# A change to a kernel

A Trainium2 kernel in raw Bass. Each change is traced through the code before it is run; then its result is given, and at the end why.

## The inputs

From the reference program:

~~~python
D_MODEL = 2048
BATCH = 1
SEQ = 256
DEPTH = 1
MIX_WIDTH = D_MODEL
POOL_WIDTH = MIX_WIDTH // 2
POOL_WINDOWS = (2, 4, 8, 16)
POOL_GROUP = POOL_WIDTH // len(POOL_WINDOWS)
ATTN_WIDTH = MIX_WIDTH - POOL_WIDTH
HEAD_DIM = 128
N_HEADS = ATTN_WIDTH // HEAD_DIM
DILATED_PATTERNS = ((128, 1), (512, 4), (2048, 16))
MAX_WINDOW = max(w for w, _ in DILATED_PATTERNS)
Q_BLOCK = 128
IN_WIDTH = POOL_WIDTH + 3 * ATTN_WIDTH
D_FF = 4 * D_MODEL
NORM_EPS = 1e-6
N_BRANCH = 4
BRANCH_WIDTH = 512
EPS = 1e-6
N_MOD = 6
DA_HEADS = 4
DA_QK_DIM = 64
DA_V_DIM = 128
N_BUCKETS = 32
MAX_DISTANCE = 128
ML_HEADS = 4
ML_DIM = 128
ML_CONV = 4
GLA_HEADS = 4
GLA_DK = 64
GLA_DV = 128
GLA_RANK = 16
GLA_TAU = 16.0
CHUNK = 64
S5_CH = 16
S5_GROUPS = BRANCH_WIDTH // S5_CH
S5_STATE = 64
FFN_HIDDEN = -(-(8 * D_MODEL) // (3 * 256)) * 256
DA_QK_W = DA_HEADS * 2 * DA_QK_DIM
DA_V_W = DA_HEADS * DA_V_DIM
ML_W = ML_HEADS * ML_DIM
GLA_K_W = GLA_HEADS * GLA_DK
GLA_V_W = GLA_HEADS * GLA_DV
def setup_inputs(seed=0):
    out = dict(first_inputs(seed))
    for name, value in second_inputs(seed + 1).items():
        if name != "x":
            out[name + "_2"] = value
    return out
def setup_inputs(seed=0):
    import zlib
    import numpy as np
    out = dict(_drawn_inputs(seed))
    spreads = {}
    factors = {'ada_b_2': 3.315,
     'norm_g_2': 7.569,
     'gla_ba_2': 6.012,
     's5_a_re_2': 64.0,
     's5_a_im_2': 64.0,
     's5_log_dt_2': 64.0,
     's5_b_re_2': 64.0,
     's5_b_im_2': 64.0,
     's5_c_re_2': 64.0,
     's5_c_im_2': 64.0,
     's5_glu_b_2': 64.0,
     'b_gate_2': 36.443,
     'rel_bias_2': 7.784}
    for name, (base, spread) in spreads.items():
        noise = np.random.default_rng([zlib.crc32(name.encode()), seed]).standard_normal(out[name].shape)
        drawn = base * np.exp(spread * noise) if base else spread * noise
        out[name] = __import__('jax').numpy.asarray(drawn.astype(out[name].dtype))
    for name, factor in factors.items():
        out[name] = (out[name] * factor).astype(out[name].dtype)
    return out
~~~

## The kernel

This version passes the check below. Parts that the changes do not touch are left out, as marked.

~~~python
from contextlib import ExitStack
import numpy as np
import concourse.bass as bass
from concourse import mybir
F32 = mybir.dt.float32
F32R = mybir.dt.float32r
ALU = mybir.AluOpType
ACT = mybir.ActivationFunctionType
AX_X = mybir.AxisListType.X
P = 128
S = 256
D = 2048
KT = D // P
# ... lines 14 to 18 left out
FT = COLS // P
# ... lines 20 to 35 left out
HEADS = 8
# ... lines 37 to 62 left out
ADA_COLS = 768
ADA_F = ADA_COLS // P
ADA_GROUPS = 6 * D // ADA_COLS
ADA_RING = 4
ADA_ACC, ADA_SLOTS = 56, 59
G_IN, G_OUT, G_MLP, G_IN2, G_GATE, G_OUT2 = 0, 2, 4, 12, 13, 15
# ... lines 69 to 77 left out
for _n, _w in (("ident", P), ("dist", CW), ("count", CW), ("causal", P), ("levels", len(GLA_LEVELS) * P),
# ... lines 79 to 96 left out
VEC_COLS = (len(VEC_GROUPS) - 1) * P + VEC_ROWS[-1]
# ... lines 98 to 104 left out
def s5_columns(inputs):
# ... lines 106 to 109 left out
    steps = np.repeat(np.reshape(inputs["s5_log_dt_2"], (16, 2)).T, S5_STATE, axis=0)
    return np.ascontiguousarray(np.concatenate(b + c + [steps], axis=1))
def shape_constants():
    c = {n: np.zeros((P, w), np.float32) for n, (_, w) in CONST.items()}
    c["ident"][:] = np.eye(P)
# ... lines 115 to 126 left out
    for g, w in enumerate(POOL_WINDOWS):
        c["poolfix"][:, g * POOL_PAD:(g + 1) * POOL_PAD] = 1.0 / np.minimum(np.arange(POOL_PAD) + 1, w)
    for ii in range(4):
        for g in range(8):
            c["s5b"][:, ii * 8 + g] = (g == 2 * ii + np.arange(P) // S5_STATE)
    for g in range(8):
        c["s5c"][:, g] = np.arange(P) // S5_CH == g
    for h in range(BR_HEADS):
        c["rowsel"][h, h * P:(h + 1) * P] = 1.0
    n = S - 1 - np.arange(384)
    exact = N_BUCKETS // 2
    large = exact + (np.log(np.maximum(n, 1) / exact) / np.log(MAX_DISTANCE / exact) * (N_BUCKETS - exact)).astype(int)
    bucket = np.where(n < exact, n, np.minimum(large, N_BUCKETS - 1))
    for i in range(384):
        if n[i] >= 0:
            c["rowsel"][64 + bucket[i], i] = 1.0
        else:
            c["rowsel"][64 + N_BUCKETS, i] = NEG
    return np.concatenate([c[n] for n in CONST], axis=1)
SEMS = """const_in gain_turned gain_ready vec_in tokens_in small_in x_turned cs_ready lam_sums lam_exps
bias_rows_ready bias_psum bias_copied bias_in hi_ready lo_ready unit_done drained0 drained1 sq_ready sum_ready
var_ready std_ready normed hop_hi hop_ready tok_sums tok_var tok_guess inv_psum xT_ready gain_rows wide_in mix_read
pool_w_in pooled pool_psum pool_ready a_scores a_masked a_negmax a_exp a_probs a_probsT_psum a_probsT
a_out_psum a_out hid_sq hid_turned hid_hi hid_ready ada_used mod_psum mod_ready small_w_in gates_ready d_scores
d_masked d_negmax d_exp d_probs d_probsT_psum d_probsT d_out_psum d_out branch_ready hn_sq hn_sum
hn_var hn_std m_conv m_silu m_absz m_log m_rows m_bc m_BT m_qk m_A m_E m_S m_ST_psum m_ST m_out_psum
m_out m_sig g_z_psum g_z g_absz g_log g_arg g_exp g_qk g_att_psum g_att_read g_att g_x_copied
g_out_psum g_out g_sig s_dt s_trig s_sin s_pow s_table s_pad s_turned s_BT s_bu_psum s_bu s_x s_cpad s_cturned s_CT
s_y_psum s_y s_z s_glu_psum s_glu x_normed x_parked x_back op_hi sig_free merged_hi merged_ready res_ready stored
act_chain dve_chain pool_chain scratch_out rows_ready inverse_ready cleared""".split()
def two_blocks(nc, a, consts, columns, x_by_dim, s5_in, out):
    ctx = ExitStack()
    def sb(name, shape, dt=F32):
        return ctx.enter_context(nc.sbuf_tensor(name, shape, dt))
    sem = {n: ctx.enter_context(nc.semaphore(n)) for n in SEMS}
    x_in = [ctx.enter_context(nc.semaphore(f"x_in{i}")) for i in range(4)]
    raw_landed = [ctx.enter_context(nc.semaphore(f"raw_landed{i}")) for i in range(RAW)]
    ada_landed = [ctx.enter_context(nc.semaphore(f"ada_landed{i}")) for i in range(ADA_RING)]
    drained = [sem["drained0"], sem["drained1"]]
    const = sb("const", [P, CONST_COLS])
    vecs = sb("vecs", [P, VEC_COLS])
    x = sb("x", [P, KT, S])
    hop_hi = sb("hop_hi_part", [P, KT, S], F32R)
    hop_lo = sb("hop_lo_part", [P, KT, S], F32R)
    hid_hi = sb("hid_hi_part", [P, 2, FT, S], F32R)
    hid_lo = sb("hid_lo_part", [P, 2, FT, S], F32R)
    w_raw = sb("w_raw", [P, RAW, UK, COLS])
    w_hi = sb("w_hi", [P, LEAD, UK, COLS], F32R)
    w_lo = sb("w_lo", [P, LEAD, UK, COLS], F32R)
    NT = 72
    arena = sb("arena", [P, NT, S])
    ones = sb("ones", [P, P])
# ... lines 179 to 184 stand in the diff
    sums = sb("token_sums", [P, 6, TT, 4])
    tok_var, tok_guess, tok_inv = (sb(n, [P, 6 * TT]) for n in ("tok_var", "tok_guess", "tok_inv"))
    st = sb("st", [P, 2, 16])
    lam = arena[:, 52, :].rearrange("p (a b) -> p a b", a=4)
    lam_prod = arena[:, 53, 0:2 * DA_DIM].rearrange("p (a b) -> p a b", a=2)
    lam_s = sb("lam_s", [P, 8])
    bias_all = sb("bias_table", [P, BR_HEADS])
    BROWS = slice(64, 64 + N_BUCKETS + 1)
    bias_table = bias_all[BROWS, :]
    gate_b = sb("gate_b", [BR_HEADS, 2])
    row_store = sb("row_store", [P, 2, S])
    gate_rows = row_store[0:BR_HEADS]
    gla_a, wa2 = (row_store[64:64 + GLA_RANK, i, :] for i in range(2))
    BT = sb("BT", [P, TT, BR_HEADS])
    s5b = [sb(n, [P, 16, S5_CH]) for n in ("s5b_re", "s5b_im")]
    s5c = [sb(n, [P, 4, S5_STATE]) for n in ("s5c_re", "s5c_im")]
    s5v = sb("s5v", [P, 16, 16])
    s5pow = [std[:, i * P:(i + 1) * P].rearrange("p (l i) -> p l i", l=8) for i in range(2)]
    gain_scratch = nc.dram_tensor("gain_scratch", [2, D], F32, kind="Internal")
    x_scratch = nc.dram_tensor("x_scratch", [P, KT, S], F32, kind="Internal")
    bias_scratch = nc.dram_tensor("bias_scratch", [BR_HEADS, P, 384], F32, kind="Internal")
    PS = [ctx.enter_context(nc.psum_tensor(f"ps{i}", [P, 512], F32)) for i in range(8)]
# ... lines 207 to 210 left out
    def vec(name, i=0, n=1):
        g, r, k = VEC[name]
        return vecs[:, g * P + r + i:g * P + r + i + n]
# ... lines 214 to 217 left out
    ident = C("ident")
# ... lines 219 to 227 left out
    def span(t, off, n):
        return arena[:, :, :].rearrange("p a b -> p (a b)")[:, t * S + off:t * S + off + n]
# ... lines 230 to 257 left out
    def _(sp):
# ... lines 259 to 264 left out
        def load(R, j, src, cond=True):
# ... lines 266 to 268 left out
        def ada(slots, j, g, col):
            for i, u in enumerate(slots):
                if u + ADA_AHEAD == j:
                    k = i % KT
                    more = (g if isinstance(g, int) else 1) + i // KT > 0 or k >= ADA_RING
                    if more:
                        sp.wait_ge(sem["ada_used"], (g + i // KT) * KT + (k - ADA_RING + 1))
# ... lines 276 to 280 left out
        sp.dma_start(vecs[:], columns).then_inc(sem["vec_in"], 16)
# ... lines 282 to 285 left out
        for g in range(2):
            for j in range(4 * UA):
                if g == 0 and j < RAW:
                    continue
                ada(ADA_ONE if g else ADA_FIRST, j, G_IN + g, ada_cols(G_IN + g))
# ... lines 291 to 302 left out
        with sp.Fori(0, MLP_SUPER // 2 - 1) as i:
# ... lines 304 to 306 left out
            for j in range(4 * UA):
                par, u = j // (2 * UA), j % (2 * UA)
                ada(ADA_ONE, j, i + G_MLP, lambda _: bass.ds(ada_col, ADA_COLS))
                if u < UA:
                    load(R_MLP + 1 + 4 * i, j, w_up[u, :, :, bass.ds(cols[par], COLS)])
                else:
                    n, k = (u - UA) // UB, (u - UA) % UB
                    load(R_MLP + 1 + 4 * i, j, w_down[bass.ds(rows[UB * par + k], 1), :, :, n * COLS:(n + 1) * COLS]
# ... lines 315 to 323 left out
        for c in range(12):
            for q in range(UA):
                ada(ADA_ONE, UA * c + q, G_IN2, ada_cols(G_IN2))
                if c == 3:
                    sp.wait_ge(sem["lo_ready"], (R_IN2 + 3) * 8 + q - RAW + 1)
                    for at, col in ((0, COL_GATES), (32, COL_GATES + BR_HEADS)):
                        sp.dma_start(w_raw[:, q % RAW, :, at:at + BR_HEADS],
                                     w_in2[q, :, :, col:col + BR_HEADS]).then_inc(sem["small_w_in"], 16)
# ... lines 332 to 350 left out
        with sp.Fori(0, FFN_SUPER - 1) as c:
# ... lines 352 to 354 left out
            for q in range(2 * UA):
                load(R_FFN + 2 + 3 * c, q, w_ffn_in[q % UA, :, :, bass.ds(ca if q < UA else cg, COLS)])
            for n in range(4):
                for k in range(UB):
                    load(R_FFN + 2 + 3 * c, 2 * UA + UB * n + k,
                         w_ffn_out[bass.ds(rows[k], 1), :, :, n * COLS:(n + 1) * COLS].rearrange("a p k n -> (a p) k n"))
# ... lines 361 to 369 left out
    def _(pe):
        def mm(o, w, r, start=True, stop=True):
            return nc.tensor.matmul(o, w, r, start=start, stop=stop, skip_group_check=True)
        def unit(R, j, s, hi, lo, k0, first, last, ftiles=FT):
            pe.wait_ge(sem["lo_ready"], R * 8 + (j + 1))
            slot = j % LEAD
            for f in range(ftiles):
                o = SETS[s][f // 2][:, (f % 2) * S:(f % 2 + 1) * S]
                cols = slice(f * P, (f + 1) * P)
                for k in range(UK):
                    mm(o, w_hi[:, slot, k, cols], hi[:, k0 + k], start=first and k == 0 and f % 2 == 0, stop=False)
                    mm(o, w_hi[:, slot, k, cols], lo[:, k0 + k], start=False, stop=False)
                    m = mm(o, w_lo[:, slot, k, cols], hi[:, k0 + k], start=False, stop=last and k == UK - 1)
            m.then_inc(sem["unit_done"], 1)
        def early_unit(j, s, last):
# ... lines 385 to 388 left out
            for f in range(FT):
                o, cols = place(f)
                for k in range(UK):
                    mm(o, w_hi[:, slot, k, cols], hop_hi[:, UK * j + k], start=j == 0 and k == 0 and f % 2 == 0, stop=False)
                    mm(o, w_hi[:, slot, k, cols], hop_lo[:, UK * j + k], start=False, stop=False)
            pe.wait_ge(sem["lo_ready"], R_IN * 8 + (j + 1))
            for f in range(FT):
                o, cols = place(f)
                for k in range(UK):
                    m = mm(o, w_lo[:, slot, k, cols], hop_hi[:, UK * j + k], start=False, stop=last and k == UK - 1)
            m.then_inc(sem["unit_done"], 1)
        def token_unit(R, j, s, hi, lo, k0, first, last):
            pe.wait_ge(sem["lo_ready"], R * 8 + (j + 1))
            slot = j % LEAD
            for k in range(UK):
                for t in range(TT):
                    o, rows = SETS[s][t][:], slice(t * P, (t + 1) * P)
                    mm(o, hi[:, k0 + k, rows], w_hi[:, slot, k, :], start=first and k == 0, stop=False)
                    mm(o, hi[:, k0 + k, rows], w_lo[:, slot, k, :], start=False, stop=False)
                    m = mm(o, lo[:, k0 + k, rows], w_hi[:, slot, k, :], start=False, stop=last and k == UK - 1)
            m.then_inc(sem["unit_done"], 1)
        def chunk(R, j0, H, s, hi=hop_hi, lo=hop_lo, nu=UA, ftiles=FT, ready=None, between=None):
# ... lines 411 to 417 left out
        def token_chunk(R, j0, H, s, hi=hop_hi, lo=hop_lo, nu=UA, ready=None, between=None):
# ... lines 419 to 425 left out
        def norm_sum(n, groups):
            sq = T(NORM_SQ[n], NORM_TILES[n])
            for g in groups:
                pe.wait_ge(sem["sq_ready"], 2 * (n - 1) + g + 1)
                for k in range(4 * g, 4 * g + 4):
                    m = mm(NORM_BANK, ones[:], sq[:, k], start=k == 0, stop=k == NORM_TILES[n] - 1)
# ... lines 432 to 434 left out
        def turn_chunk(n, c, src, banks):
            for f in range(FT):
                for t in range(TT):
                    m = nc.tensor.transpose(PS[banks[f // 2]][:, ((f % 2) * TT + t) * P:((f % 2) * TT + t + 1) * P],
                                            src[:, t, c * COLS + f * P:c * COLS + (f + 1) * P], ident)
            m.then_inc(sem["x_turned"], 1)
        def turn_hidden(src, m, sig, count):
            pe.wait_ge(sig, count)
            pe.wait_ge(sem["hid_ready"], m)
            for f in range(FT):
                for t in range(TT):
                    i = nc.tensor.transpose(PS[5 + f // 2][:, ((f % 2) * TT + t) * P:((f % 2) * TT + t + 1) * P],
                                            src[:, t, f * P:(f + 1) * P], ident)
            i.then_inc(sem["hid_turned"], 1)
        def scores(o, q, k):
            mm(o[:, 0:P], q[:, 0:P], k[:, 0:P])
            return mm(o[:, P:CW], q[:, P:S], k[:, 0:S])
        def turn_probs(o, p):
            for b in range(3):
                m = nc.tensor.transpose(o[:, b * P:(b + 1) * P], p[:, b * P:(b + 1) * P], ident)
            return m
        def weighted_values(o, v, pt):
            mm(o[:, 0:S], v[:, 0:P], pt[:, 0:S], stop=False)
            return mm(o[:, P:S], v[:, P:S], pt[:, S:CW], start=False)
# ... lines 459 to 468 stand in the diff
        def pool_product(groups, banks):
            pool_w = T(32, 8)
            pe.wait_ge(sem["pool_w_in"], 16)
            for g, bank in zip(groups, banks):
                pe.wait_ge(sem["pooled"], POOL_ORDER.index(g) + 1)
                for f in range(2):
                    for c in range(2):
                        m = mm(PS[bank][:, f * S:(f + 1) * S], pool_w[:, 2 * g + c, f * P:(f + 1) * P], T(2 * g + c),
                               start=c == 0 and f == 0, stop=c == 1)
                m.then_inc(sem["pool_psum"], 1)
        def first_mixer(u):
            if u == 14:
                pe.wait_ge(sem["inverse_ready"], 1)
                for t in range(TT):
                    m = mm(PS[4][:, t * P:(t + 1) * P], ones[:], span(46, t * P, P))
                m.then_inc(sem["inv_psum"], 1)
            if u == 17:
                pe.wait_ge(drained[0], H_IN + 2)
                pe.wait_ge(sem["const_in"], 16)
                pe.wait_ge(sem["bias_rows_ready"], 1)
                for h in range(BR_HEADS):
                    m = mm(PS[4 + h][:, 0:384], span(50, h * P, P)[BROWS, :], C("rowsel", n=384)[BROWS, :])
                m.then_inc(sem["bias_psum"], 1)
            for g in range(2):
                if u == (27, 57)[g]:
                    if g == 0:
# ... lines 495 to 501 stand in the diff
                        stored(p)
                    if h >= 1:
                        pe.wait_ge(sem["a_masked"], h)
                    scores(PS[4], T(8 + h), T(16 + h)).then_inc(sem["a_scores"], 1)
                if u == SCORES_AT[h] + TURN_LATER:
                    pe.wait_ge(sem["a_probs"], h + 1)
                    if h >= 1:
                        pe.wait_ge(sem["a_probsT"], h)
                    turn_probs(PS[6], span(46, CW * (h % 2), CW)).then_inc(sem["a_probsT_psum"], 1)
                if h < HEADS // 2 and u == SCORES_AT[h] + TURN_LATER + 1:
                    pe.wait_ge(sem["a_probsT"], h + 1)
                    if h == 0:
                        pe.wait_ge(sem["mod_ready"], G_IN + 1)
                    else:
                        pe.wait_ge(sem["a_out"], h)
                    weighted_values(PS[7], T(24 + h), span(49, CW * h, CW)).then_inc(sem["a_out_psum"], 1)
            if u == 57:
                pe.wait_ge(sem["a_masked"], HEADS)
                pool_product(POOL_ORDER[0:2], (4, 5))
            if u == 59:
                pe.wait_ge(sem["a_probsT"], HEADS)
                pe.wait_ge(sem["mod_ready"], G_IN + 2)
# ... lines 524 to 533 left out
            (token_chunk if IN_ORDER[p] >= 6 else chunk)(R_IN, UA * p, H_IN + p // 2, p % 2, between=first_mixer)
        def last_heads(u):
            if u in (1, 2):
                i = u - 1
                if i == 0:
                    stored(7)
                for h in range(2):
                    g = 2 * i + h
                    m = weighted_values(PS[(7, 5)[i]][:, h * S:(h + 1) * S], T(28 + g), span(49, CW * g, CW))
                m.then_inc(sem["a_out_psum"], 1)
            if u == 3:
                norm_sum(2, range(2))
            for c in range(3):
                if u == OUT_LAST[c] + 2:
                    pe.wait_ge(drained[c % 2], H_OUT + c // 2 + 2)
                    if c == 0:
                        pe.wait_ge(sem["a_out"], HEADS // 2 + 2)
                    else:
                        pe.wait_ge(sem["xT_ready"], TURNED[3] + c)
                    turn_chunk(3, c, x_tok, (5, 6))
            for g in range(2):
# ... lines 555 to 560 stand in the diff
                pe.wait_ge(drained[c % 2], H_OUT + c // 2 + 1)
            if c == 0:
                normed(2)(q)
            token_unit(R_OUT, j, c % 2, hop_hi, hop_lo, UK * q, q == 0, q == UA - 1)
            last_heads(j)
        def down(R, j0, H, s0, par, ready, between=None):
            pe.wait_ge(sem["hid_ready"], ready)
            for n in range(4):
                s = (s0 + n) % 2
                token_chunk(R, j0 + UB * n, H + (s0 + n) // 2, s, hid_hi[:, par], hid_lo[:, par], UB, between=between)
        def last_rows(q):
            if q == 3:
                pe.wait_ge(drained[1], H_MLP + 1)
                pe.wait_ge(sem["xT_ready"], TURNED[3] + 3)
                turn_chunk(3, 3, x_tok, (5, 6))
            normed(3)(q)
        def turn_at(at, m):
            def steps(u):
                if u == at:
                    turn_hidden(HID_TOK, m, sem["hid_sq"], m + 1)
            return steps
        token_chunk(R_MLP, 0, H_MLP, 0, ready=last_rows)
        with pe.Fori(0, MLP_SUPER // 2 - 1) as i:
            R, H = R_MLP + 1 + 4 * i, H_MLP + 5 * i
            def group_sum(u):
                if u == 26:
                    modulation((i + (G_MLP + 1)) * KT)
# ... lines 588 to 591 left out
        R, H = R_MLP + 29, H_MLP + 35
        token_chunk(R, 0, H, 1, between=turn_at(3, MLP_SUPER - 2))
        down(R, 8, H + 1, 0, 0, MLP_SUPER - 1, between=turn_at(11, MLP_SUPER - 1))
        def last_group(u):
            if u == 21:
                modulation((G_MLP + MLP_SUPER // 2) * KT)
# ... lines 598 to 603 left out
            turn_chunk(n, c, Y_TOK if n == 7 else SCALED_TOK, banks)
        def scaled_rows(n):
            def steps(q):
                if q in (0, 2, 4):
                    turn_scaled(n, q // 2 + 1)
                normed(n)(q)
            return steps
        pe.wait_ge(sem["hid_ready"], MLP_SUPER)
        pe.wait_ge(sem["mod_ready"], G_IN2)
        turn_scaled(5, 0)
        def turn_gain(bank):
            nc.tensor.transpose(PS[bank][:, 0:P], gains[:], ident).then_inc(sem["gain_turned"], 1)
        def gain_steps(u):
            if u == 12:
                pe.wait_ge(sem["gain_ready"], 1)
                pe.wait_ge(sem["xT_ready"], TURNED[5] + 4)
                turn_gain(4)
        for c in range(4):
            if c == 2:
                token_chunk(R_IN2, UA * c, H_IN2 + c // 2, c % 2, between=gain_steps)
# ... lines 624 to 630 stand in the diff
                if q == 0:
                    for c in range(2):
                        pe.wait_ge(drained[c], H_IN2 + 3 - c)
                    if h >= 1:
                        pe.wait_ge(sem["d_masked"], 2 * h)
                    else:
                        pe.wait_ge(sem["gain_rows"], 1)
                    for m in range(2):
                        scores(PS[4 + m], T(h)[64 * m:64 * m + 64], T(4 + h)[64 * m:64 * m + 64]).then_inc(sem["d_scores"], 1)
                if q == 3 and h == 3:
                    pe.wait_ge(sem["m_rows"], 1)
                    pe.wait_ge(sem["d_probsT"], h)
                    for t in range(TT):
                        m = mm(PS[7][:, CW + t * BR_HEADS:CW + (t + 1) * BR_HEADS], span(43, t * P, P)[0:BR_HEADS, :],
                               ident[0:BR_HEADS, 0:BR_HEADS])
                    m.then_inc(sem["m_BT"], 1)
                if q == 5:
                    if h == 0:
                        pe.wait_ge(sem["mod_ready"], G_IN2 + 1)
                    elif h < 3:
# ... lines 651 to 664 left out
        def head_norm(n):
            pe.wait_ge(sem["hn_sq"], n + 1)
            for b in range(2):
                m = mm(PS[6 + b][:, :], ones[:], flat(T((34, 44)[n] + 2 * b, 2)))
            m.then_inc(sem["hn_sum"], 1)
        def mlstm_steps(h):
            def steps(u):
# ... lines 672 to 674 left out
                if h == 0 and q == 1:
                    pe.wait_ge(sem["d_masked"], 2 * BR_HEADS)
                    for t in range(2):
                        m = mm(PS[4][:, t * S:(t + 1) * S], wa2[:, t * P:(t + 1) * P], gla_a, start=t == 0)
                    m.then_inc(sem["g_z_psum"], 1)
                if q == 2:
# ... lines 681 to 688 left out
                    mm(PS[4][:, 0:S], C("rowsel", BR_HEADS, h * P, P), T(40)[0:BR_HEADS, :]).then_inc(sem["m_bc"], 1)
# ... lines 690 to 704 left out
        def gla_steps(u):
            if u % 4 == 2 and u // 4 < GLA_STEPS:
# ... lines 707 to 713 left out
                for h in range(BR_HEADS):
# ... lines 715 to 717 left out
                    if level == P:
                        m = mm(o[:, (h // 2) * P:(h // 2 + 1) * P], k[:, 0:P], q[:, P:S])
                    else:
                        for t in range(TT):
                            m = mm(o[:, (h // 2) * S + t * P:(h // 2) * S + (t + 1) * P],
                                   k[:, t * P:(t + 1) * P], q[:, t * P:(t + 1) * P])
                m.then_inc(sem["g_att_psum"], 1)
            if u == 36:
# ... lines 726 to 729 left out
                for h in range(BR_HEADS):
# ... lines 731 to 733 left out
                    mm(o[:, 0:P], v[:, 0:P], att[:, 0:P], start=h % 2 == 0)
                    mm(o[:, P:S], v[:, 0:P], span(54, h * P, P), start=False, stop=False)
                    m = mm(o[:, P:S], v[:, P:S], att[:, P:S], start=False)
# ... lines 737 to 739 left out
        def s5_steps(t, u):
            if u == 1:
# ... lines 742 to 746 left out
                for part in range(2):
                    for ii in range(4):
                        m = nc.tensor.transpose(PS[4 + part][:, ii * P:(ii + 1) * P], span(52 + 2 * part, ii * P, P), ident)
                m.then_inc(sem["s_turned"], 1)
            if u == 3:
# ... lines 752 to 756 left out
                for part in range(2):
                    for ii in range(4):
                        m = mm(PS[6 - 2 * part + ii // 2][:, (ii % 2) * S:(ii % 2 + 1) * S], span(44 + 2 * part, ii * P, P),
                               T(40 + t), start=ii % 2 == 0)
                m.then_inc(sem["s_bu_psum"], 1)
            if u == 6:
                pe.wait_ge(sem["s_cpad"], t + 1)
                pe.wait_ge(sem["s_bu"], t + 1)
                for part in range(2):
                    for ii in range(4):
                        m = nc.tensor.transpose(PS[4 + part][:, ii * P:(ii + 1) * P], span(66 + 2 * part, ii * P, P), ident)
                m.then_inc(sem["s_cturned"], 1)
            if u == 19:
                pe.wait_ge(sem["s_CT"], t + 1)
                pe.wait_ge(sem["s_x"], t + 1)
                for part in range(2):
                    for ii in range(4):
                        m = mm(PS[6][:, 0:S], span(48 + 2 * part, ii * P, P), T(32 + 4 * part + ii),
                               start=part == 0 and ii == 0, stop=part == 1 and ii == 3)
                m.then_inc(sem["s_y_psum"], 1)
        def last_steps(u):
            if u == 2:
                pe.wait_ge(sem["s_z"], 1)
                pe.wait_ge(sem["pool_w_in"], 32)
                glu = flat(T(16, 8)).rearrange("p (k n) -> p k n", k=4)
                for f in range(4):
                    for k in range(4):
                        m = mm(PS[4 + f // 2][:, (f % 2) * S:(f % 2 + 1) * S], glu[:, k, f * P:(f + 1) * P], T(24 + k),
                               start=f % 2 == 0 and k == 0, stop=k == 3)
# ... lines 786 to 791 stand in the diff
            steps = (gla_steps, lambda u: s5_steps(u // 20, u % 20), lambda u: s5_steps(2 + u // 20, u % 20), last_steps)[i]
            for n in range(4):
                chunk(R, 10 * n, H + n, 0, between=steps)
                if n == 0:
                    pe.wait_ge(sem["hid_ready"], i + (MLP_SUPER + 1))
                chunk(R, 10 * n + UA, H + n, 1, hid_hi[:, 0], hid_lo[:, 0], UB, between=steps)
        def mix_sums(u):
            if u == 26:
                modulation((G_OUT2 + 1) * KT)
        def merged_split(q):
            pe.wait_ge(sem["merged_ready"], q // 2 + 1)
        for c in range(4):
            token_chunk(R_OUT2, UA * c, H_OUT2 + c // 2, c % 2, ready=merged_split if c == 0 else None, between=mix_sums)
        pe.wait_ge(sem["mod_ready"], ADA_GROUPS)
        turn_scaled(7, 0)
        base = MLP_SUPER + 4
        def gain_last(u):
            if u == 12:
                pe.wait_ge(sem["gain_ready"], 2)
                pe.wait_ge(sem["xT_ready"], TURNED[7] + 4)
                turn_gain(4)
# ... lines 813 to 827 left out
        R, H = R_FFN + 2 + 6 * PAIRS, H_FFN + 1 + 6 * PAIRS
# ... lines 829 to 834 left out
    def _(act):
        def copy(o, i, scale=1.0):
            return nc.scalar.activation(o, i, ACT.Copy, scale=scale)
        def split(R, j, first=False, cols=COLS):
# ... lines 839 to 854 left out
        def token_square(i, c, src, spare):
            for t in range(TT):
                m = nc.scalar.activation(span(spare, t * COLS, COLS), src[:, t, part(c)], ACT.Square, accum_out=sums[:, i, t, c:c + 1])
# ... lines 858 to 873 left out
        def then(ins):
            chained[0] += 1
            ins.then_inc(sem["act_chain"], 1)
            act.wait_ge(sem["act_chain"], chained[0])
# ... lines 878 to 891 left out
        def guess(n):
            act.wait_ge(sem["var_ready"], n)
            inverse_root(std[:], var[:]).then_inc(sem["std_ready"], 1)
        act.wait_ge(sem["cleared"], 1)
        copy(tok_guess[:, 0:1], ones[:, 0:1])
# ... lines 897 to 906 left out
        def first_mixer(u):
# ... lines 908 to 925 left out
            for h in range(HEADS):
# ... lines 927 to 933 left out
                if u == SCORES_AT[h] + TURN_LATER:
                    act.wait_ge(sem["a_probsT_psum"], h + 1)
                    if h >= HEADS // 2:
                        act.wait_ge(sem["a_out_psum"], h - HEADS // 2 + 1)
                    copy(span(49, CW * (h % 4), CW), PS[6][:, 0:CW]).then_inc(sem["a_probsT"], 1)
                if h < HEADS // 2 and u == SCORES_AT[h] + TURN_LATER + 1:
                    act.wait_ge(sem["a_out_psum"], h + 1)
                    copy(T(8 + h), PS[7][:, 0:S]).then_inc(sem["a_out"], 1)
# ... lines 942 to 958 left out
        for j in range(4 * UA):
            split(R_OUT, j + LEAD)
            if j == 0:
                act.wait_ge(sem["a_out"], HEADS // 2)
                squares(2, 0, 8)
            if j in (1, 2):
                act.wait_ge(sem["a_out_psum"], HEADS // 2 + j)
                copy(T(10 + 2 * j, 2), halves(PS[(7, 5)[j - 1]][:])).then_inc(sem["a_out"], 1)
            if j == 2:
                act.wait_ge(sem["a_out"], HEADS // 2 + 2)
# ... lines 969 to 981 left out
        def hidden_relu(s, H, m):
            if not isinstance(m, int) or m > 0:
                act.wait_ge(sem["hid_turned"], m)
# ... lines 985 to 988 left out
            nc.scalar.activation(T(0, FT), T(0, FT), ACT.Square).then_inc(sem["hid_sq"], 1)
        def hidden_hi(par, m):
            act.wait_ge(sem["hid_turned"], m + 1)
            for b in range(2):
                i = copy(hid_hi[:, par, 2 * b:2 * b + 2], halves(PS[5 + b][:]))
            i.then_inc(sem["hid_hi"], 1)
# ... lines 995 to 1029 left out
        def mid_rows(c):
            turned_rows(5, c, lambda k: gain5[:, k:k + 1], lambda k: mod[:, k:k + 1])
# ... lines 1032 to 1035 left out
        def narrow_wait(c, q):
            if (c, q) in ((3, 0), (3, RAW)):
                act.wait_ge(sem["small_w_in"], 16 * 2 * (q + RAW))
# ... lines 1039 to 1070 left out
        act.sem_inc(sem["gates_ready"], 1)
# ... lines 1072 to 1141 left out
        def gla_steps(u):
# ... lines 1143 to 1153 left out
            if u == 36:
                act.wait_ge(sem["hid_ready"], MLP_SUPER + 1)
# ... lines 1156 to 1183 left out
        def last_steps(u):
# ... lines 1185 to 1187 left out
            if u == 2:
# ... lines 1189 to 1192 left out
                m.then_inc(sem["s_glu"], 1)
        for i in range(4):
            source = (0, 4, 0, 24)[i]
            for j in range(40):
                split(R_GATE + 5 * i, j + LEAD)
                if j == (4 if i == 3 else 0):
# ... lines 1199 to 1201 left out
                    copy(hid_hi[:, 0], T(source, FT)).then_inc(sem["op_hi"], 1)
                if j % 10 == 7:
# ... lines 1204 to 1207 left out
                    else:
                        if (i, n) == (1, 0):
                            act.wait_ge(sem["hid_ready"], MLP_SUPER + 2)
# ... lines 1211 to 1235 left out
        def ffn_rows(c):
            turned_rows(7, c, lambda k: gain7[:, k:k + 1], lambda k: mod[:, 3 * KT + k:3 * KT + k + 1])
# ... lines 1238 to 1260 left out
        R, m = R_FFN + 2 + 6 * PAIRS, 2 * PAIRS + MLP_SUPER
# ... lines 1262 to 1277 left out
    def _(dve):
        V = nc.vector
        steps = [0]
        def then(ins):
            steps[0] += 1
            ins.then_inc(sem["dve_chain"], 1)
            dve.wait_ge(sem["dve_chain"], steps[0])
        def stt(o, i0, scalar, i1, op0, op1, **k):
            return V.scalar_tensor_tensor(o, i0, scalar, i1, op0, op1, **k)
        def split(R, j, cols=COLS):
# ... lines 1288 to 1301 left out
        def token_variance(k, i, sig, count):
            dve.wait_ge(sig, count)
            v = tok_var[:, TT * i:TT * (i + 1)]
            then(V.reduce_sum(v, sums[:, i], axis=AX_X))
# ... lines 1306 to 1310 left out
        def norm(n, src, gain, midway=None):
            dve.wait_ge(sem["sum_ready"], n)
            V.tensor_scalar(var[:], NORM_BANK, 1.0 / (NORM_TILES[n] * P), EPS, ALU.mult, ALU.add).then_inc(sem["var_ready"], 1)
# ... lines 1314 to 1338 left out
        V.memset(ones[:], 1.0)
# ... lines 1340 to 1355 left out
        def bias_rows():
            dve.wait_ge(sem["small_in"], 16 * N_SMALL)
            for h in range(BR_HEADS):
                m = V.tensor_scalar(span(50, h * P, P)[BROWS, :], ones[BROWS, :],
                                    bias_table[:, h:h + 1], None, ALU.mult)
            m.then_inc(sem["bias_rows_ready"], 1)
            then(V.tensor_tensor(lam_prod, lam[:, 0::2, :], lam[:, 1::2, :], ALU.mult))
            V.reduce_sum(lam_s[:, 0:2], lam_prod, axis=AX_X).then_inc(sem["lam_sums"], 1)
        def negative_lambda():
            dve.wait_ge(sem["lam_exps"], 1)
            then(V.tensor_tensor(lam_s[:, 4:5], lam_s[:, 3:4], lam_s[:, 2:3], ALU.subtract))
            then(V.tensor_scalar(lam_s[:, 5:6], lam_s[:, 4:5], -LAM_INIT, None, ALU.add))
        neg_lam = lam_s[:, 5:6]
        def ada(slots, j, g):
            for i, u in enumerate(slots):
                if u == j:
                    k = i % KT
                    slot = k % ADA_RING
                    acc = span(ADA_ACC, 0, ADA_COLS)
                    w = span(ADA_SLOTS, slot * ADA_COLS, ADA_COLS)
                    dve.wait_ge(ada_landed[slot], ((g + i // KT) * (KT // ADA_RING) + (k // ADA_RING + 1)) * 16)
                    if k == 0:
                        m = V.tensor_scalar(acc, w, cs[:, 0:1], None, ALU.mult)
                    else:
# ... lines 1380 to 1390 stand in the diff
                s, stat = span(46, CW * (h % 2), CW), st[:, h % 2]
                if u == SCORES_AT[h]:
                    dve.wait_ge(sem["a_scores"], h + 1)
                    if h >= 2:
                        dve.wait_ge(sem["a_probsT_psum"], h - 1)
                    slope = 2.0 ** (-8.0 * (h + 1) / HEADS)
                    stt(s, C("dist"), slope / A_SCALE, PS[4][:, 0:CW], ALU.mult, ALU.add).then_inc(sem["a_masked"], 1)
                    dve.wait_ge(sem["a_masked"], h + 1)
                    for qt, cols in enumerate(QT):
                        m = V.reduce_max(stat[:, qt:qt + 1], s[:, cols], axis=AX_X)
                    then(m)
                    V.tensor_scalar(stat[:, 2:4], stat[:, 0:2], -A_SCALE, None, ALU.mult).then_inc(sem["a_negmax"], 1)
                if u == SCORES_AT[h] + 2:
                    dve.wait_ge(sem["a_exp"], h + 1)
                    for qt, cols in enumerate(QT):
                        m = stt(s[:, cols], s[:, cols], 1.0, C("count")[:, cols], ALU.mult, ALU.mult,
                                accum_out=stat[:, 4 + qt:5 + qt])
                    then(m)
                    then(V.reciprocal(stat[:, 6:8], stat[:, 4:6]))
                    for qt, cols in enumerate(QT):
                        m = V.tensor_scalar(s[:, cols], s[:, cols], stat[:, 6 + qt:7 + qt], None, ALU.mult)
# ... lines 1412 to 1424 left out
        for j in range(8 * UA):
            split(R_IN, j + LEAD)
            if j == 11:
                token_variance(1, SUM_X, sem["tok_sums"], 1)
            if j == 12:
                token_inverse(1, SUM_X)
                dve.wait_ge(sem["const_in"], 16)
                for t in range(TT):
                    m = V.tensor_scalar(span(46, t * P, P), ident, inverse(SUM_X, t), None, ALU.mult)
                m.then_inc(sem["inverse_ready"], 1)
            if j == 8:
                dve.wait_ge(sem["cs_ready"], 1)
            if j == 14:
                dve.wait_ge(sem["inv_psum"], 1)
                then(V.tensor_copy(inv0, PS[4][:, 0:S]))
                scaled_chunk(0)
            if j == 15:
                bias_rows()
            if j == 17:
                negative_lambda()
            if j % UA == UA - 1 and 0 < j // UA < 7:
# ... lines 1446 to 1452 stand in the diff
        for j in range(4 * UA):
            split(R_OUT, j + LEAD)
            if j == 3:
                norm(2, of_arena(8), lambda k: vec("attn_out_norm_g", k))
            if j == 2 * UA:
                modulation(G_OUT)
            ada(ADA_TWO, j, G_OUT)
            for c in range(4):
                if j == OUT_LAST[c]:
                    add_tokens(R_OUT, j, c % 2, x_tok, c)
            if 0 <= j - 3 * UA < 6:
                lo_pair(3, j - 3 * UA)
        modulation(G_OUT + 1)
        def hidden_lo(par, m):
            dve.wait_ge(sem["hid_hi"], m + 1)
            for b in range(2):
                i = V.tensor_tensor(hid_lo[:, par, 2 * b:2 * b + 2], halves(PS[5 + b][:]),
                                    hid_hi[:, par, 2 * b:2 * b + 2].bitcast(F32), ALU.subtract)
            i.then_inc(sem["hid_ready"], 1)
        def down_ends(R, j, j0, s0, at):
# ... lines 1473 to 1486 left out
        with dve.Fori(0, MLP_SUPER // 2 - 1) as i:
            R, H = R_MLP + 1 + 4 * i, H_MLP + 5 * i
            for j in range(4 * UA):
# ... lines 1490 to 1495 left out
                if j == 28:
                    modulation(i + G_MLP)
        dve.wait_ge(sem["mod_ready"], G_MLP + MLP_SUPER // 2 - 1)
        then(stt(gain5, mod[:, KT:2 * KT], 1.0, vec("norm_g_2", 0, KT), ALU.add, ALU.mult))
        V.tensor_tensor(gain6, mod[:, 2 * KT:3 * KT], vec("norm_g_2", KT, KT), ALU.mult).then_inc(sem["gain_ready"], 1)
        dve.wait_ge(sem["gain_ready"], 1)
        dve.wait_ge(sem["wide_in"], 16)
        for j in range(3 * UA):
# ... lines 1504 to 1509 left out
            if j == 22:
                modulation(G_MLP + MLP_SUPER // 2 - 1)
# ... lines 1512 to 1519 left out
        V.reduce_sum(mid, sums[:, SUM_MID], axis=AX_X)
        then(V.reduce_sum(both, sums[:, SUM_Y], axis=AX_X))
# ... lines 1522 to 1575 left out
                then(V.tensor_tensor(v(T0), s0, s0, ALU.mult))
                then(V.tensor_tensor(c1, c0, c0, ALU.mult))
                then(V.tensor_tensor(c1, c1, v(T0), ALU.subtract))
                then(stt(s1, c0, 2.0, s0, ALU.mult, ALU.mult))
        coefficients = {4: s5_angle, 8: s5_discrete, 9: s5_factor, 10: s5_inputs,
                        12: lambda: s5_powers(range(3)), 14: lambda: s5_powers(range(3, 6)),
                        16: lambda: s5_powers(range(6, 8))}
        def projection_unit(c, q):
            ahead = (UA * c + q + LEAD) // UA
            split(R_IN2, UA * c + q + LEAD, cols=P if ahead == 3 else COLS)
        for j in range(4 * UA):
            projection_unit(j // UA, j % UA)
            if j < 2:
                lo_pair(5, 2 * j + 4)
                lo_pair(5, 2 * j + 5)
            if 4 <= j < 8:
                c = j - 4
                for t in range(TT):
                    m = V.tensor_scalar(x_tok[:, t, part(c)], Y_TOK[:, t, part(c)], inverse(SUM_MID, t), None, ALU.mult)
                m.then_inc(sem["x_normed"], 1)
            ada(ADA_ONE, j, G_IN2)
# ... lines 1597 to 1603 stand in the diff
                dve.wait_ge(sem["bias_in"], 32)
            dve.wait_ge(sem["d_scores"], 2 * h + m + 1)
            stt(s, PS[4 + m][:, 0:CW], DA_SCALE, span(28, h * CW, CW), ALU.mult, ALU.add).then_inc(sem["d_masked"], 1)
            dve.wait_ge(sem["d_masked"], 2 * h + m + 1)
            for qt, cols in enumerate(QT):
                i = V.reduce_max(st[:, 0, 4 + 2 * m + qt:5 + 2 * m + qt], s[:, cols], axis=AX_X)
            then(i)
            V.tensor_scalar(st[:, 0, 2 * m:2 * m + 2], st[:, 0, 4 + 2 * m:6 + 2 * m], -1.0, None,
                            ALU.mult).then_inc(sem["d_negmax"], 1)
        def attention_probs(h):
            dve.wait_ge(sem["d_exp"], 2 * h + 2)
            then(V.reciprocal(st[:, 1, 4:8], st[:, 1, 0:4]))
            then(V.tensor_scalar(st[:, 1, 6:8], st[:, 1, 6:8], neg_lam, None, ALU.mult))
            e0, e1, p = span(34, 0, CW), span(34, CW, CW), span(37, 0, CW)
            for qt, cols in enumerate(QT):
                i = V.tensor_scalar(e0[:, cols], e0[:, cols], st[:, 1, 4 + qt:5 + qt], None, ALU.mult)
            then(i)
            if h >= 1:
                dve.wait_ge(sem["d_probsT_psum"], h)
            for qt, cols in enumerate(QT):
                i = stt(p[:, cols], e1[:, cols], st[:, 1, 6 + qt:7 + qt], e0[:, cols], ALU.mult, ALU.add)
# ... lines 1625 to 1636 left out
        for h in range(BR_HEADS):
            for q in range(UA):
# ... lines 1639 to 1643 left out
                if h == 0 and q == 4:
                    dve.wait_ge(sem["gates_ready"], 1)
                    then(V.tensor_scalar(z, z, gate_b[:, 1:2], None, ALU.add))
                    stt(soft, z, -1.0, z, ALU.mult, ALU.max).then_inc(sem["m_absz"], 1)
                if h == 1 and q == 4:
                    dve.wait_ge(sem["m_log"], 1)
                    then(stt(soft, z, 0.0, soft, ALU.min, ALU.subtract))
                    then(V.tensor_tensor_scan(b, ones[0:rows, 0:1].to_broadcast([rows, S]), soft, 0.0, ALU.mult, ALU.add))
                    stt(a_row, ig, gate_b[:, 0:1], b, ALU.add, ALU.subtract).then_inc(sem["m_rows"], 1)
        def mlstm_weights(h):
# ... lines 1654 to 1660 left out
            for qt, cols in enumerate(QT):
                m = V.reduce_max(st[:, 0, qt:qt + 1], e[:, cols], axis=AX_X)
# ... lines 1663 to 1695 left out
        for h in range(BR_HEADS):
            for q in range(UA):
# ... lines 1698 to 1710 left out
                if h == 2 and q == 5:
# ... lines 1712 to 1716 left out
                    for t in range(2):
                        m = V.tensor_tensor_scan(run[:, t, 1:S + 1], ones[:, 0:1].to_broadcast([P, S]), la[:, t], 0.0,
# ... lines 1719 to 1726 left out
        def gla_steps(u):
# ... lines 1728 to 1734 left out
            if u % 4 == 3 and n < GLA_STEPS - 1:
                level = turned_level(n)
                dve.wait_ge(sem["g_att_psum"], n + 1)
                mask = (C("levels", lo=n * P, n=P) if level else ident).unsqueeze(1).to_broadcast([P, 4, P])
# ... lines 1739 to 1806 left out
        def last_steps(u):
            if u == 0:
                s5_output(3)
            if u == 3:
                dve.wait_ge(sem["s_glu"], 1)
                V.tensor_tensor(T(24, 4), T(24, 4), T(28, 4), ALU.mult).then_inc(sem["branch_ready"], 1)
            for g in range(2):
                if u == ADA_GATE[KT * g + KT - 1] + 3:
                    modulation(G_GATE + g)
            ada(ADA_GATE, u, G_GATE)
        for i in range(4):
            R, H = R_GATE + 5 * i, H_GATE + 4 * i
            source = (0, 4, 0, 24)[i]
            for j in range(40):
                split(R, j + LEAD)
                if j == (5 if i == 3 else 1):
                    dve.wait_ge(sem["op_hi"], i + 1)
                    V.tensor_tensor(hid_lo[:, 0], T(source, FT), hid_hi[:, 0].bitcast(F32),
                                    ALU.subtract).then_inc(sem["hid_ready"], 1)
# ... lines 1826 to 1844 left out
        for j in range(4 * UA):
            split(R_OUT2, j + LEAD)
            ada(ADA_ONE, j, G_OUT2)
            if j == 20:
                dve.wait_ge(sem["mod_ready"], G_OUT2)
                then(stt(gain7, mod[:, 4 * KT:5 * KT], 1.0, vec("norm_g_2", 2 * KT, KT), ALU.add, ALU.mult))
            if j == 28:
                modulation(G_OUT2)
            if j == 30:
                dve.wait_ge(sem["mod_ready"], ADA_GROUPS)
                V.tensor_tensor(gain8, mod[:, 5 * KT:6 * KT], vec("norm_g_2", 3 * KT, KT), ALU.mult).then_inc(sem["gain_ready"], 1)
# ... lines 1856 to 1901 left out
        R, H, m0 = R_FFN + 2 + 6 * PAIRS, H_FFN + 1 + 6 * PAIRS, MLP_SUPER + 2 * PAIRS
# ... lines 1903 to 1913 left out
        R = R + 6
# ... lines 1915 to 1932 left out
    def _(pool):
        G = nc.gpsimd
        steps = [0]
        def then(ins):
            steps[0] += 1
            ins.then_inc(sem["pool_chain"], 1)
            pool.wait_ge(sem["pool_chain"], steps[0])
# ... lines 1940 to 1984 left out
        pool.wait_ge(sem["a_out_psum"], HEADS // 2 + 2)
# ... lines 1986 to 1991 left out
        pool.dma_start(bias[:, :, 0:P], bass.AP(tensor, P - 1 + P, at + [[1, P]])).then_inc(sem["bias_in"], 16)
        pool.dma_start(bias[:, :, P:CW], bass.AP(tensor, P - 1, at + [[1, S]])).then_inc(sem["bias_in"], 16)
# ... lines 1994 to 1999 left out
        pool.wait_ge(sem["mod_ready"], G_IN2 + 1)
# ... lines 2001 to 2094 left out
~~~

## The check

Each version is built for the chip and then run in the instruction-level simulator with its race detector on. The run must end, and the outputs must be finite and agree with the reference within bounds. A version can fail by a data race, a semaphore race, a deadlock, NaN or inf, wrong values, a read of memory that it has not written, or a refusal by the build. The simulator fills memory that was never written with NaN and refuses most reads of bytes that still belong to an earlier tile.

## Change 1, to the kernel above

~~~diff
--- before.py
+++ after.py
@@ -179,6 +179,7 @@
     var, std, rstd = (sb(n, [P, S]) for n in ("var", "std", "rstd"))
     cs = sb("cs", [P, KT])
     mod = sb("mod", [P, 6 * KT])
+    mod_sum = sb("mod_sum", [P, ADA_F])
     gains = sb("gains", [P, P])
     gain5, gain6, gain7, gain8 = (gains[:, i * KT:(i + 1) * KT] for i in range(1, 5))
     gain_rows = arena[:, 71, 0:P]
@@ -459,10 +460,10 @@
         def turn_pair(o, src):
             nc.tensor.transpose(o[:, 0:P], src[:, 0:P], ident)
             return nc.tensor.transpose(o[:, P:S], src[:, P:S], ident)
-        def modulation(used):
+        def modulation(used, spare=4):
             pe.wait_ge(sem["ada_used"], used)
             for f in range(ADA_F):
-                m = mm(PS[7][:, f:f + 1], span(ADA_ACC, f * P, P), ones[:, 0:1])
+                m = nc.tensor.transpose(PS[(7, spare)[f // 3]][:, (f % 3) * P:(f % 3 + 1) * P], span(ADA_ACC, f * P, P), ident)
             m.then_inc(sem["mod_psum"], 1)
         def stored(p):
             pe.wait_ge(drained[p % 2], H_IN + p // 2 + 2)
@@ -495,7 +496,8 @@
                         pe.wait_ge(sem["bias_copied"], 1)
                     else:
                         pe.wait_ge(sem["a_out"], HEADS // 2)
-                    modulation((G_IN + g + 1) * KT)
+                        pe.wait_ge(sem["a_probsT"], HEADS)
+                    modulation((G_IN + g + 1) * KT, (5, 6)[g])
             for h in range(HEADS):
                 if u == SCORES_AT[h]:
                     for p in ((0, 1, 2) if h == 0 else (3, 4) if h == 4 else ()):
@@ -555,6 +557,7 @@
                 if u == 16 * g + 15:
                     if g == 0:
                         pe.wait_ge(sem["a_out"], HEADS // 2 + 1)
+                        pe.wait_ge(sem["var_ready"], 2)
                     modulation((G_OUT + g + 1) * KT)
         for j, (c, q) in enumerate(OUT_ORDER):
             if q == 0:
@@ -624,7 +627,7 @@
             else:
                 chunk(R_IN2, UA * c, H_IN2 + c // 2, c % 2, ftiles=1 if c == 3 else FT, ready=scaled_rows(5) if c == 0 else None,
                       between=gain_steps)
-        modulation((G_IN2 + 1) * KT)
+        modulation((G_IN2 + 1) * KT, 6)
         def attention_steps(h):
             def steps(u):
                 q = u % UA
@@ -786,6 +789,7 @@
                 m.then_inc(sem["s_glu_psum"], 1)
             for g in range(2):
                 if u == ADA_GATE[KT * g + KT - 1] + 2:
+                    pe.wait_ge(sem["s_glu"], 1)
                     modulation((G_GATE + g + 1) * KT)
         for i in range(4):
             R, H = R_GATE + 5 * i, H_GATE + 4 * i
@@ -1380,11 +1384,15 @@
                         dve.wait_ge(sem["ada_used"], (g + i // KT) * KT + k)
                         m = stt(acc, w, cs[:, k:k + 1], acc, ALU.mult, ALU.add)
                     m.then_inc(sem["ada_used"], 1)
-        def modulation(g):
+        def modulation(g, spare=4):
             dve.wait_ge(sem["mod_psum"], g + 1)
+            for b in range(2):
+                m = V.reduce_sum(mod_sum[:, 3 * b:3 * b + 3], PS[(7, spare)[b]][:, 0:3 * P].rearrange("p (f n) -> p f n", f=3),
+                                 axis=AX_X)
+            then(m)
             vg, r, _ = VEC["ada_b_2"]
             cols = bass.ds(g * ADA_F, ADA_F)
-            V.tensor_tensor(mod[:, cols], PS[7][:, 0:ADA_F], vecs[:, bass.ds(g * ADA_F + (vg * P + r), ADA_F)],
+            V.tensor_tensor(mod[:, cols], mod_sum[:], vecs[:, bass.ds(g * ADA_F + (vg * P + r), ADA_F)],
                             ALU.add).then_inc(sem["mod_ready"], 1)
         def first_mixer(u):
             for h in range(HEADS):
@@ -1446,7 +1454,7 @@
                 scaled_chunk(j // UA)
             ada(ADA_ONE if j >= 32 else ADA_FIRST, j % 32, G_IN + j // 32)
             if j in (28, 58):
-                modulation(G_IN + j // 32)
+                modulation(G_IN + j // 32, (5, 6)[j // 32])
             first_mixer(j)
             if j == 61:
                 norm(1, of_arena(0), lambda k: vec("pool_out_norm_g", k), midway=lambda: scaled_chunk(7))
@@ -1597,7 +1605,7 @@
             if j in coefficients:
                 coefficients[j]()
         dve.sem_inc(sem["s_pow"], 1)
-        modulation(G_IN2)
+        modulation(G_IN2, 6)
         def attention_scores(h, m):
             s = span(34, CW * m, CW)
             if (h, m) == (0, 0):
~~~

### Trace

1. Hunks in diff order.
   - SBUF gains `mod_sum` [P, 6] fp32, 24 bytes per partition.
   - PE `modulation` replaces six one-column matmuls into bank 7 with six 128-column transposes, three in bank 7 and three in bank `spare` (default 4).
   - `first_mixer`: spare is 5 for g=0 and 6 for g=1, with a new wait `a_probsT >= HEADS` for g=1.
   - Output projection, g=0: new wait `var_ready >= 2`.
   - After the first four chunks of R_IN2: spare 6.
   - `last_steps`: new wait `s_glu >= 1`.
   - DVE `modulation`: two `reduce_sum` into `mod_sum`, a `then(m)`, and a `tensor_tensor` that reads `mod_sum`.
   - DVE callers pass spare (5, 6) at j = 28 and 58, and 6 for G_IN2.

2. Arithmetic. Block f of `span(ADA_ACC, f * P, P)` is transposed, so output partition m holds accumulator column m for all 128 source partitions. A free-axis sum gives the same number as the old product with `ones[:, 0:1]`. With b=0, f = 0..2 fill `mod_sum[:, 0:3]`; with b=1, f = 3..5 fill `mod_sum[:, 3:6]`. Each bank takes 3*128 = 384 fp32, under 512. Each reduction has one PSUM input and an SBUF output, which is legal on VectorE. All six columns are written before the read in program order. The values are right if the order holds.

3. Banks at u=27 (g=0), banks 7 and 5. Does the bias data still sit in bank 5? `bias_copied >= 1` precedes the call. The next printed write of bank 5 is `pool_product` at u=57, after head 0's `mod_ready >= 1`. Closed by those two waits.

4. Banks at u=57 (g=1), banks 7 and 6. The wait `a_probsT >= 8` covers head 7's copy out of bank 6. Could it block its own producer? The g loop stands before the head loop, so it blocks only if `SCORES_AT[7] + TURN_LATER >= 57`. `SCORES_AT` and `TURN_LATER` are in omitted lines, so nothing is concluded. The later call at u=59 waits for `mod_ready >= 2`.

5. Output projection, banks 7 and 4. `a_out >= HEADS // 2 + 1` covers the copy of bank 7. `var_ready` is incremented by the DVE instruction that reads `NORM_BANK`, and its count 2 is norm(2), called at DVE j=3. PE asks at u=15, after `norm_sum(2)` at u=3. No cycle here. The second group's `ada_used` total is reached only after DVE has issued the first `modulation`, at j=16.

6. G_IN2, banks 7 and 6. `gain_steps` at u=12 has waited for `xT_ready >= TURNED[5] + 4`, and `mod_ready >= G_IN2` came earlier. The gain transpose stays in bank 4, which this call avoids. Attention at q=5, h=0 waits for `mod_ready >= G_IN2 + 1`; q=0 writes only banks 4 and 5.

7. Gate phase. The glu product fills banks 4 and 5 at u=2, and ACT raises `s_glu` at its u=2. The modulation follows the last of 16 slices plus 2 units, and `s_glu >= 1` protects bank 4. In R_OUT2 the call at u=26 is followed by `mod_ready >= ADA_GROUPS` before `turn_scaled(7, 0)`.

8. The new DVE dependency. `mod_sum` is written by `reduce_sum` and read by the next `tensor_tensor` on the same engine. The Trainium skill (VectorE: DVE Perf Modes) says the drain does not make a same-engine read-after-write safe without a semaphore. The order therefore rests on `then(m)`:
   `steps[0] += 1`, `ins.then_inc(sem["dve_chain"], 1)`, `dve.wait_ge(sem["dve_chain"], steps[0])`.
   The threshold is a Python integer fixed when the instruction is emitted. In straight-line code such as j = 28 and 58, each call gets a fresh threshold, and the wait is exact.

9. Is every caller straight-line? No. `with dve.Fori(0, MLP_SUPER // 2 - 1) as i:` contains `if j == 28: modulation(i + G_MLP)`. G_MLP = 4 and G_IN2 = 12, with group G_MLP + MLP_SUPER // 2 - 1 as the last before G_IN2, so MLP_SUPER // 2 = 8 and the loop has 7 trips. The body is emitted once, so this `then` has one constant N. Neighbouring loop waits use expressions in i, as `mod_psum` does through `g + 1`; this one does not.

10. Trips by hand, taking the chain at N-1 on entry.
   - Trip i=0: the reduction raises it to N, and `wait_ge(N)` is exact.
   - Trip i=1: the chain is already N before the reductions, so `wait_ge(N)` passes at once. The `tensor_tensor` for g=5 can read `mod_sum` while the second reduction is unfinished.
   - Trip i=3: the chain is N+2 before the reduction, with the same result.
   - Trip i=6: the chain is N+5, with the same result.

   Does anything else between them order this? The two reductions carry no other increment, and no instruction but that stale wait lies between the last one and the reader. `mod_psum` precedes both. Nothing closes it.

11. After the loop the chain holds six more than `steps[0]`. The following `then(stt(gain5, ...))` waits for a number already met. That site has `gain_ready` behind it, but `then(V.tensor_tensor(v(T0), s0, s0, ...))` and the chained c1 updates rely on `then` alone, so they lose their order too. Lines omitted inside the loop could hold other statements, but the printed `then` has no loop term and the diff adds no correction. `mod_sum` exists only in the printed hunks.

12. Weighing. The bank reuse mostly closes by printed waits, with u=57 depending on omitted constants. The stale chain wait is independent of schedule: from the second trip, a write and a read of `mod_sum` on the Vector engine have nothing ordering them. Wrong sums could also follow, and the stale count resembles a semaphore fault, but the first thing met should be the unordered access to SBUF. The forecast is a data race in the second trip of the MLP loop.

Verdict before the run: it fails with a data race (chance of passing: 5 in 100).

### Result

The version failed with a data race.

~~~text
RaceCondition: Single-core race (core 0)
READ(mod_sum) without proper synchronization with prior op WRITE(mod_sum) which is DVE instruction #501, but this READ is only synchronized with DVE instructions through #495.
Prior Instruction I-17473 : DVE TensorReduce wait:S[mod_psum]>=R[DVE_tmp_17470] out=[dt.float32@mod_sum_set:[[6, 128], [1, 3]]] in=[dt.float32@ps7_set:[[512, 128], [128, 3], [1, 128]]] op=AluOpType.add axis=AxisListType.X 
Current Instruction I-17476 : DVE TensorTensor out=[dt.float32@mod_set:R[DVE_tmp_17487][[96, 128], [1, 6]]] in=[dt.float32@mod_sum_set:[[6, 128], [1, 6]], dt.float32@vecs_set:R[DVE_tmp_17483][[400, 128], [1, 6]]] op=AluOpType.add  update:S[mod_ready]++1
~~~

## Trying a fix

Steps 9 to 11 found this. The READ is `tensor_tensor` I-17476. The WRITE, DVE #501 (I-17473), is the bank 7 reduction; synchronization stops at #495. The added `then(m)` has one threshold for seven trips. The repair needs a count that follows `g`.

~~~diff
--- before.py
+++ after.py
@@ -148,5 +148,5 @@
 var_ready std_ready normed hop_hi hop_ready tok_sums tok_var tok_guess inv_psum xT_ready gain_rows wide_in mix_read
 pool_w_in pooled pool_psum pool_ready a_scores a_masked a_negmax a_exp a_probs a_probsT_psum a_probsT
-a_out_psum a_out hid_sq hid_turned hid_hi hid_ready ada_used mod_psum mod_ready small_w_in gates_ready d_scores
+a_out_psum a_out hid_sq hid_turned hid_hi hid_ready ada_used mod_psum mod_summed mod_ready small_w_in gates_ready d_scores
 d_masked d_negmax d_exp d_probs d_probsT_psum d_probsT d_out_psum d_out branch_ready hn_sq hn_sum
 hn_var hn_std m_conv m_silu m_absz m_log m_rows m_bc m_BT m_qk m_A m_E m_S m_ST_psum m_ST m_out_psum
@@ -1390,5 +1390,6 @@
                 m = V.reduce_sum(mod_sum[:, 3 * b:3 * b + 3], PS[(7, spare)[b]][:, 0:3 * P].rearrange("p (f n) -> p f n", f=3),
                                  axis=AX_X)
-            then(m)
+            m.then_inc(sem["mod_summed"], 1)
+            dve.wait_ge(sem["mod_summed"], g + 1)
             vg, r, _ = VEC["ada_b_2"]
             cols = bass.ds(g * ADA_F, ADA_F)
~~~

Each group raises `mod_summed` once, in order, so `g + 1` is exact on every trip, and `dve_chain` again matches `steps[0]` after the loop. The next increment stands behind the wait. The added semaphore should fit in the 256 on the core, of which some are reserved. The run had reached the MLP loop, so the earlier bank reuse got through; the risk left is in the later uses of banks 4 and 6, where some lines are left out. Chance of passing: 85 in 100.

The patched version passed the check.

The pass confirms that a count following `g` orders the reader on every trip. The patch cures the fault and adds no order beyond the wait that change 1 intended; it costs one semaphore and keeps the transposes and the bank split. No run tested the loosened `dve_chain` waits after the loop alone, though the patch restores their count. The printed lines show no other place to mend, and the patched version was not run on a chip.

## Why change 1 failed

The deciding rule comes from the code, a fixed threshold against a repeated increment, and from the VectorE page of the Trainium skill: the drain does not protect a same-engine read-after-write. Before the change `modulation` had one Vector instruction, reading bank 7 behind `mod_psum`, so nothing stood between. The b=1 reduction and the reader are adjacent, so harm on a chip is likely; not run.

The trace in hindsight. Steps 9 and 10 decided it, and their counts hold: 16 // 2 - 1 = 7 trips, group 5 at i=1, chain N+5 before the reduction at i=6.
Step 10 spoke of the second reduction; the message names the first, which the same stale wait leaves unordered. The trip in step 12 is inferred, not printed.
Step 4 rested on the omitted `SCORES_AT` and `TURN_LATER`, step 5 on the omitted `ADA_TWO` and `NORM_BANK`. The patched version keeps those waits and banks and passes, which settles both doubts for the simulator.
The second fault, step 11's surplus of six on `dve_chain`, was not reported; the patched version does not have it, since its `modulation` no longer touches that chain.

To carry over. When a change adds a helper that waits on a Python-counted semaphore to a function, check every caller for a hardware loop such as `Fori`: the threshold must grow with the trip, or the semaphore must be brought back to its starting count on each trip. A surplus left uncorrected also loosens the later waits on that chain.
